# A change to a kernel

A Trainium2 kernel in Tile. Each change is traced through the code before it is run; then its result is given, and at the end why.

## The inputs

From the reference program:

~~~python
D_MODEL = 1024
BATCH = 1
SEQ = 512
DEPTH = 1
CTX_LEN = 256
GRID_W = 64
A_HEADS = 4
A_DK = 128
A_DV = 128
A_KW = A_HEADS * A_DK
A_VW = A_HEADS * A_DV
A_CHUNK = 64
B_WIDTH = 512
HYENA_ORDER = 2
HYENA_SHORT = 3
HYENA_EMB = 33
HYENA_BANDS = (HYENA_EMB - 1) // 2
HYENA_FFN = 64
HYENA_FAST_DECAY = 0.3
HYENA_SLOW_DECAY = 1.5
HYENA_TARGET = 1e-2
HYENA_SHIFT = 0.05
HYENA_L1_EPS = 1e-6
D_FF = 2816
N_MOD = 9
RMS_EPS = 1e-6
COL_V = 0
COL_FFW = COL_V + A_VW
COL_FBW = COL_FFW + A_KW
COL_Q = COL_FBW + A_KW
COL_G = COL_Q + A_KW
COL_HY = COL_G + A_VW
COL_MERGE = COL_HY + 3 * B_WIDTH
IN_COLS = COL_MERGE + 2 * D_MODEL
kernel_name = 'hgrn2_hyena_macaron_dit_layer'
_drawn_inputs = setup_inputs
def setup_inputs(seed: int = 0) -> dict:
    key = jax.random.key(seed)
    ks = jax.random.split(key, 32)
    nrm = jax.random.normal
    f32 = jnp.float32
    d = D_MODEL
    return {
        'x': nrm(ks[0], (BATCH, SEQ, d), f32),
        'c': nrm(ks[1], (BATCH, d), f32),
        'ctx': nrm(ks[2], (BATCH, CTX_LEN, d), f32),
        'c_ctx': nrm(ks[3], (d,), f32),
        'mod_w': nrm(ks[4], (DEPTH, d, N_MOD * d), f32) * d ** -0.5,
        'mod_b': nrm(ks[5], (DEPTH, N_MOD * d), f32) * 0.01,
        'ffn_w_gate': nrm(ks[6], (DEPTH, 2, d, D_FF), f32) * d ** -0.5,
        'ffn_w_up': nrm(ks[7], (DEPTH, 2, d, D_FF), f32) * d ** -0.5,
        'ffn_w_down': nrm(ks[8], (DEPTH, 2, D_FF, d), f32) * D_FF ** -0.5,
        'w_in': nrm(ks[9], (DEPTH, d, IN_COLS), f32) * d ** -0.5,
        'hgrn_lb_logits': nrm(ks[10], (DEPTH + 1, 2, A_KW), f32) * 0.1,
        'hgrn_norm_w': 1.0 + 0.1 * nrm(ks[11], (DEPTH, A_DV), f32),
        'hyena_conv_w': nrm(ks[12], (DEPTH, HYENA_SHORT, 3 * B_WIDTH), f32) * HYENA_SHORT ** -0.5,
        'hyena_conv_b': nrm(ks[13], (DEPTH, 3 * B_WIDTH), f32) * 0.01,
        'hyena_w1': nrm(ks[14], (DEPTH, HYENA_EMB, HYENA_FFN), f32) * HYENA_EMB ** -0.5,
        'hyena_b1': nrm(ks[15], (DEPTH, HYENA_FFN), f32) * 0.1,
        'hyena_freq1': 1.0 + 0.1 * nrm(ks[16], (DEPTH, HYENA_FFN), f32),
        'hyena_w2': nrm(ks[17], (DEPTH, HYENA_FFN, HYENA_FFN), f32) * HYENA_FFN ** -0.5,
        'hyena_b2': nrm(ks[18], (DEPTH, HYENA_FFN), f32) * 0.1,
        'hyena_freq2': 1.0 + 0.1 * nrm(ks[19], (DEPTH, HYENA_FFN), f32),
        'hyena_w3': nrm(ks[20], (DEPTH, HYENA_FFN, HYENA_ORDER * 2 * B_WIDTH), f32) * HYENA_FFN ** -0.5,
        'hyena_bias': nrm(ks[21], (DEPTH, HYENA_ORDER, B_WIDTH), f32),
        'w_proj_a': nrm(ks[22], (DEPTH, A_VW, d), f32) * A_VW ** -0.5,
        'w_proj_b': nrm(ks[23], (DEPTH, B_WIDTH, d), f32) * B_WIDTH ** -0.5,
        'w_out': nrm(ks[24], (DEPTH, d, d), f32) * d ** -0.5,
        'final_norm_w': 1.0 + 0.1 * nrm(ks[25], (d,), f32),
    }
def setup_inputs(seed=0):
    import zlib
    import numpy as np
    out = dict(_drawn_inputs(seed))
    spreads = {}
    factors = {'ctx': 26.515,
     'c_ctx': 8.0,
     'mod_b': 3.46,
     'hgrn_lb_logits': 21.868,
     'hgrn_norm_w': 2.971,
     'hyena_conv_b': 8.0,
     'hyena_freq1': 6.401,
     'hyena_freq2': 29.19}
    for name, (base, spread) in spreads.items():
        noise = np.random.default_rng([zlib.crc32(name.encode()), seed]).standard_normal(out[name].shape)
        drawn = base * np.exp(spread * noise) if base else spread * noise
        out[name] = __import__('jax').numpy.asarray(drawn.astype(out[name].dtype))
    for name, factor in factors.items():
        out[name] = (out[name] * factor).astype(out[name].dtype)
    return out
~~~

## The kernel

This version passes the check below. Parts that the changes do not touch are left out, as marked.

~~~python
import math
from contextlib import ExitStack
import numpy as np
import concourse.bass as bass
import concourse.tile as tile
from concourse import mybir
from concourse._compat import with_exitstack
F32 = mybir.dt.float32
F32R = mybir.dt.float32r
BF16 = mybir.dt.bfloat16
U8 = mybir.dt.uint8
AF = mybir.ActivationFunctionType
ALU = mybir.AluOpType
PSUM = bass.MemoryType.PSUM
DRAM = bass.MemoryType.DRAM
P = 128
L = 512
C = 256
T = L + C
D = 1024
KT = D // P
FT = 22
NH = 4
GROUPS = ((0, 8), (8, 15), (15, 22))
EPS = 1e-6
GRID_W = 64
EMB = 33
TWO_PI_A = 6.28125
TWO_PI_B = 2.0 * math.pi - 6.28125
MAGIC = 12582912.0
PI_IN = 3.1415925
MT_FFW, MT_FBW, MT_Q, MT_G, MT_HY, MT_MA, MT_MB = 4, 8, 12, 16, 20, 32, 40
S_MODB, S_LB, S_NW, S_CW, S_CB, S_FNW = 0, 72, 88, 89, 125, 137
S_COLS = 145
class Clock:
    def __init__(self):
        self.pe = 0.0
        self.vec = 0.0
    def step(self, cost):
        pe, vec = cost
        self.pe += pe
        if vec:
            self.vec = max(self.vec, self.pe) + vec
    def fill(self, filler):
        c = next(filler, None)
        if c is None:
            return False
        self.pe += c[0]
        self.vec = max(self.vec, self.pe - c[0]) + c[1]
        return True
    def run(self, chains, filler, start, width=1, slack=0.6):
        todo, live = list(enumerate(chains)), []
# ... lines 53 to 66 left out
def layer_kernel(ctx: ExitStack, tc: tile.TileContext, a: dict, out: bass.AP):
    nc = tc.nc
    V, A, G, PE = nc.vector, nc.scalar, nc.gpsimd, nc.tensor
    const = ctx.enter_context(tc.tile_pool(name="const", bufs=1))
    wp = ctx.enter_context(tc.tile_pool(name="wp", bufs=1))
    mx = ctx.enter_context(tc.tile_pool(name="mx", bufs=1))
    psp = ctx.enter_context(tc.tile_pool(name="psp", bufs=1, space=PSUM))
    dr = ctx.enter_context(tc.tile_pool(name="dr", bufs=1, space=DRAM))
    def ps(name):
        return psp.tile([P, 512], F32, tag="ps", name=name, bufs=8)
    def c8(name, dims, dt=F32):
        return mx.tile([P] + dims, dt, tag="c8", name=name, bufs=8)
    def c4(name, dims, dt=F32):
        return mx.tile([P] + dims, dt, tag="c4", name=name, bufs=8)
    def c2(name, dims, dt=F32):
        return mx.tile([P] + dims, dt, tag="c2", name=name, bufs=15)
    def c1(name, dims, dt=F32):
        return mx.tile([P] + dims, dt, tag="c1", name=name, bufs=8)
    def load(dst, src):
        nc.sync.dma_start(out=dst, in_=src)
    def store(dst, src):
        nc.sync.dma_start(out=dst, in_=src)
    def split(hi, lo, x):
        A.copy(hi, x)
        V.tensor_tensor(out=lo, in0=x, in1=hi.bitcast(F32), op=ALU.subtract)
    def raw_tile(name):
        return wp.tile([P, 1024], F32, tag="wraw", name=name, bufs=3)
    RING, ONE8, TWO4 = range(3)
    hold = lambda x, kinds: [y + (k,) for y, k in zip(x, kinds)]
    plan = []
    for g, (f0, f1) in enumerate(GROUPS):
        plan += [(a[w][0, ft], 1024) for ft in range(f0, f1) for w in ("wg", "wu")]
        down = [(a["wd"][0, dm, :, f0 * P:f1 * P], (f1 - f0) * P) for dm in range(KT)]
        plan += hold(down, [ONE8] * 3 + [RING] * 5) + down[3:6] if g == len(GROUPS) - 1 else down
    plan += [None] * 52
    plan += [(a["w_pa"][i], 1024) for i in range(4)]
    plan += hold([(a["w_out"][dm], 1024) for dm in range(KT)], [ONE8] * 2 + [TWO4] * 4 + [RING] * 2)
    for g, (f0, f1) in enumerate(GROUPS):
        gu = [(a[w][1, ft], 1024) for ft in range(f0, f1) for w in ("wg", "wu")]
# ... lines 106 to 116 left out
    def allowed(f):
        if f[0] == "z":
            return f[1] == 0 or (state["conv"] and f[1] - state["heads"] < 3)
        if f[0] == "pb":
            return ("z", 3, 1) in state["done"] and state["heads"] > 1
        return True
# ... lines 123 to 138 left out
    def prefetch(ahead=2):
        while wstate["next"] < len(plan) and len(wstate["held"]) < ahead:
            src, cols, *kind = plan[wstate["next"]] or choose()
            wstate["next"] += 1
            raw = raw_tile("wraw")
            load(raw[:, :cols], src)
            if kind == [ONE8]:
                both = c8("wkeep", [2, 1024], F32R)
                hi, lo = both[:, 0], both[:, 1]
            elif kind == [TWO4]:
                hi, lo = (c4("wkeep", [1024], F32R) for _ in range(2))
            else:
                hi = wp.tile([P, 1024], F32R, tag="whi", name="whi", bufs=3)
                lo = wp.tile([P, 1024], F32R, tag="wlo", name="wlo", bufs=3)
            split(hi[:, :cols], lo[:, :cols], raw[:, :cols])
            wstate["held"].append((hi, lo))
    def weights(ahead=2):
        prefetch(max(ahead, 1))
        return wstate["held"].pop(0)
    def mm3(outs, whi, wlo, xs, first, last):
        for o, (xhi, xlo) in zip(outs, xs):
            PE.matmul(o, whi, xhi, start=first, stop=False)
            PE.matmul(o, whi, xlo, start=False, stop=False)
        for o, (xhi, xlo) in zip(outs, xs):
            PE.matmul(o, wlo, xhi, start=False, stop=last)
    sm = const.tile([P, S_COLS], F32, name="sm")
    load(sm, a["smalls"])
    cT = const.tile([P, KT, 2], F32, name="cT")
    load(cT, a["cT"])
    cvr = mx.tile([1, 2 * D], F32, tag="c8", name="cvr", bufs=8)
    load(cvr, a["cvec"])
    pe_r = const.tile([P, 4, 8], F32, name="pe_r")
    load(pe_r, a["pos_r"])
    pe_c = c1("pe_c", [4, 64])
    load(pe_c, a["pos_c"])
    ident = const.tile([P, P], F32, name="ident")
    load(ident, a["ident"])
    ones = const.tile([P, P], F32, name="ones")
    V.memset(ones, 1.0)
    eps_t = const.tile([P, 1], F32, name="eps_t")
    V.memset(eps_t, EPS)
    m_lat = const.tile([P, 72], F32, name="m_lat")
    m_ctx = const.tile([P, 40], F32, name="m_ctx")
    h2s = const.tile([64, 516], F32, name="h2s")
    sm64 = const.tile([64, 68], F32, name="sm64")
    masks = const.tile([P, 7, P], U8, name="masks")
    nhi = const.tile([P, KT, L], F32R, name="nhi")
    nlo = const.tile([P, KT, L], F32R, name="nlo")
    h_dram = dr.tile([P, KT, L], F32, name="h_dram")
    k_dram = dr.tile([2, 2, 2, P, 4 * 256], F32, name="k_dram")
    x1_dram = dr.tile([4, P, 512], F32, name="x1_dram")
    x2_dram = dr.tile([4, P, L], F32, name="x2_dram")
    th_dram = dr.tile([16, P, L], F32, name="th_dram")
    oa_dram = dr.tile([NH, P, L], F32, name="oa_dram")
    sg_dram = dr.tile([NH, P, L], F32, name="sg_dram")
    hl = [c8("hl", [4, L]) for _ in range(2)]
    hc = c8("hc", [KT, C])
    for i in range(2):
        load(hl[i], a["xT"][:, 4 * i:4 * i + 4])
    load(hc, a["ctxT"])
    lbt = const.tile([P, 6, 8], F32, name="lbt")
    l0, l1 = sm[:, S_LB:S_LB + 8], sm[:, S_LB + 8:S_LB + 16]
    V.tensor_tensor(out=lbt[:, 0], in0=l0, in1=l1, op=ALU.max)
    V.tensor_tensor(out=lbt[:, 1], in0=l0, in1=lbt[:, 0], op=ALU.subtract)
    V.tensor_tensor(out=lbt[:, 2], in0=l1, in1=lbt[:, 0], op=ALU.subtract)
    A.activation(lbt[:, 1:3], lbt[:, 1:3], AF.Exp)
    V.tensor_tensor(out=lbt[:, 3], in0=lbt[:, 1], in1=lbt[:, 2], op=ALU.add)
    V.reciprocal(out=lbt[:, 3], in_=lbt[:, 3])
    V.tensor_tensor(out=lbt[:, 0], in0=lbt[:, 1], in1=lbt[:, 3], op=ALU.mult)
    V.tensor_scalar(out=lbt[:, 4], in0=lbt[:, 0], scalar1=-0.5, scalar2=0.5, op0=ALU.mult, op1=ALU.add)
    V.tensor_scalar(out=lbt[:, 5], in0=lbt[:, 0], scalar1=0.5, scalar2=0.5, op0=ALU.mult, op1=ALU.add)
    lb_c1, lb_c0 = lbt[:, 4], lbt[:, 5]
    lb_n1 = const.tile([P, 8], F32, name="lb_n1")
    V.tensor_scalar_mul(out=lb_n1, in0=lb_c1, scalar1=-1.0)
    A.activation(cT, cT, AF.Silu)
    cvb = c8("cvb", [2, D])
    for i in range(4):
        p_ = ps("ps_cv")
        PE.matmul(p_, ones[0:1, :], cvr[:, i * 512:i * 512 + 512], start=True, stop=True)
        A.activation(cvb[:, i // 2, (i % 2) * 512:(i % 2) * 512 + 512], p_, AF.Silu)
    junk = c8("junk", [2048])
    def mod_tile(j, dm, both, alloc=None):
        raw = alloc("wmod", [1024]) if alloc else raw_tile("wmod")
        load(raw, a["mod_w"][j * 8 + dm])
        col = j * 8 + dm
        for i, m in enumerate((m_lat, m_ctx) if both else (m_lat,)):
            V.scalar_tensor_tensor(out=junk[:, 0:1024], in0=raw, scalar=1.0, in1=cvb[:, i], op0=ALU.mult, op1=ALU.mult,
                                   accum_out=m[:, col:col + 1])
    def mod_fin(j, both):
        cs = slice(j * 8, j * 8 + 8)
        for m in (m_lat, m_ctx) if both else (m_lat,):
            V.tensor_tensor(out=m[:, cs], in0=m[:, cs], in1=sm[:, S_MODB + j * 8:S_MODB + j * 8 + 8], op=ALU.add)
            if j in (1, 4, 7):
                V.tensor_scalar_add(out=m[:, cs], in0=m[:, cs], scalar1=1.0)
            if j in (2, 5, 8):
                V.tensor_scalar_mul(out=m[:, cs], in0=m[:, cs], scalar1=0.5)
    def mod_steps():
        for j in range(2, 9):
            for dm in range(8):
                mod_tile(j, dm, j < 5)
                if dm == 7:
                    mod_fin(j, j < 5)
                yield
    def hk(hs, kt):
        return hs[kt // 4][:, kt % 4] if isinstance(hs, list) else hs[:, kt]
    def sq_add(acc, x, kt, alloc, n, eng=None):
        if kt == 0:
            A.activation(acc, x, AF.Square)
            return
        t = alloc("sq", [n])
        A.activation(t, x, AF.Square)
        if eng is G:
            G.tensor_tensor(out=acc, in0=acc, in1=t, op=ALU.add)
        else:
            V.tensor_tensor(out=acc, in0=acc, in1=t, op=ALU.add)
    def rstd_steps(acc, n, name, res):
        k = n // P
        p_ = ps("ps_sum")
        for c in range(k):
            PE.matmul(p_[:, c:c + 1], acc[:, c * P:c * P + P], ones[:, 0:1], start=True, stop=True)
        rr = const.tile([P, 4], F32, tag="rr", name="rr", bufs=2)
        A.activation(rr[:, 0:k], p_[:, 0:k], AF.Sqrt, bias=eps_t, scale=1.0 / D)
        V.reciprocal(out=rr[:, 0:k], in_=rr[:, 0:k])
        dg = c2("dg", [4, P])
        for c in range(k):
            V.tensor_scalar_mul(out=dg[:, c], in0=ident, scalar1=rr[:, c:c + 1])
        yield
        pr = ps("ps_rb")
        for c in range(k):
            PE.matmul(pr[:, c * P:c * P + P], ones, dg[:, c], start=True, stop=True)
        r = (c2 if n > 256 else c1)(name, [n])
        A.copy(r, pr[:, 0:n])
        res.append(r)
        yield
    def modulate(hs, r, s, ohi, olo, m, js, jm, alloc, on_pool=False):
        n = s.stop - s.start
        for kt in range(KT):
            cs = m[:, jm * 8 + kt:jm * 8 + kt + 1]
            ch = m[:, js * 8 + kt:js * 8 + kt + 1]
            t = alloc("mt", [n])
            if on_pool:
                G.tensor_tensor(out=t, in0=hk(hs, kt)[:, s], in1=r, op=ALU.mult)
                A.activation(t, t, AF.Identity, bias=ch, scale=cs)
                A.copy(ohi[:, kt, s], t)
                G.tensor_tensor(out=olo[:, kt, s], in0=t, in1=ohi[:, kt, s].bitcast(F32), op=ALU.subtract)
            else:
                V.scalar_tensor_tensor(out=t, in0=hk(hs, kt)[:, s], scalar=cs, in1=r, op0=ALU.mult, op1=ALU.mult)
                A.activation(ohi[:, kt, s], t, AF.Identity, bias=ch)
                V.scalar_tensor_tensor(out=olo[:, kt, s], in0=t, scalar=ch, in1=ohi[:, kt, s].bitcast(F32),
                                       op0=ALU.add, op1=ALU.subtract)
            yield
    def norm_steps(acc, hs, s, ohi, olo, m, js, jm, alloc, on_pool=False):
        res = []
        yield from rstd_steps(acc, s.stop - s.start, "r", res)
        yield from modulate(hs, res[0], s, ohi, olo, m, js, jm, alloc, on_pool)
    def adv(gen, n=1):
        for _ in range(n):
            next(gen, None)
    LS, CS_ = slice(0, L), slice(0, C)
    def gate_up(ws, xs, pss):
        whi, wlo = ws
        for kt in range(KT):
            ks = slice(kt * P, kt * P + P)
            mm3(pss, whi[:, ks], wlo[:, ks], [(hi[:, kt, s], lo[:, kt, s]) for hi, lo, s in xs], kt == 0, kt == KT - 1)
    def hidden(pg, pu, n, alloc, alloc2):
        sg = alloc("sg", [n])
        md = alloc("md", [n])
        mid = alloc2("mid", [2, n], F32R)
        A.activation(sg, pg, AF.Silu)
        V.tensor_tensor(out=md, in0=pu, in1=sg, op=ALU.mult)
        split(mid[:, 0], mid[:, 1], md)
        return mid
    def down(ws, mids, outs):
        whi, wlo = ws
        nf = len(mids)
        for i in range(nf):
            ks = slice(i * P, i * P + P)
            mm3(outs, whi[:, ks], wlo[:, ks], mids[i], i == 0, i == nf - 1)
    def residual(hs, dm, s, p_, m, jg):
        x = hk(hs, dm)[:, s]
        V.scalar_tensor_tensor(out=x, in0=p_, scalar=m[:, jg * 8 + dm:jg * 8 + dm + 1], in1=x, op0=ALU.mult, op1=ALU.add)
    chi = c8("chi", [KT, C], F32R)
    clo = c8("clo", [KT, C], F32R)
    acc = c2("acc", [L])
    accc = c1("accc", [C])
    for kt in range(KT):
        v3 = hk(hl, kt).rearrange("p (r w) -> p r w", w=GRID_W)
        if kt < 4:
            e = pe_r[:, kt, :].unsqueeze(2).broadcast_to([P, 8, GRID_W])
        else:
            e = pe_c[:, kt - 4, :].unsqueeze(1).broadcast_to([P, 8, GRID_W])
        V.tensor_tensor(out=v3, in0=v3, in1=e, op=ALU.add)
        sq_add(acc, hk(hl, kt), kt, c2, L, G)
    for kt in range(KT):
        sq_add(accc, hc[:, kt], kt, c1, C, G)
    rl, rx = [], []
    stats = [rstd_steps(acc, L, "r", rl), rstd_steps(accc, C, "rc", rx)]
    pm1 = [ps("ps_m1") for _ in range(2)]
    for i in range(8):
        mod_tile(0, i, True, c4)
        raw = c4("wmod1", [1024])
        load(raw, a["mod_w1"][i])
        for q in range(2):
            PE.matmul(pm1[q][0:2, :], cT[:, i], raw[:, q * 512:q * 512 + 512], start=i == 0, stop=i == 7)
        if i >= 6:
            adv(stats[0])
            adv(stats[1])
    mrow = mx.tile([2, D], F32, tag="c8", name="mrow", bufs=8)
    for q in range(2):
        A.copy(mrow[:, q * 512:q * 512 + 512], pm1[q][0:2, :])
    prefetch()
    p_ = ps("ps_mt")
    for dm in range(8):
        PE.matmul(p_[:, 2 * dm:2 * dm + 2], mrow[:, dm * P:dm * P + P], ident[0:2, 0:2], start=True, stop=True)
    pv = p_[:, 0:16].rearrange("p (d i) -> p d i", i=2)
    V.tensor_copy(m_lat[:, 8:16], pv[:, :, 0])
    V.tensor_copy(m_ctx[:, 8:16], pv[:, :, 1])
    mod_fin(1, True)
    mod_fin(0, True)
    g1 = modulate(hl, rl[0], LS, nhi, nlo, m_lat, 0, 1, c2)
    g2 = modulate(hc, rx[0], CS_, chi, clo, m_ctx, 0, 1, c1, True)
    for _ in range(KT):
        adv(g1)
        adv(g2)
    def filter_net():
        mf = raw_tile("mf")
        load(mf[:, 0:896], a["masks"])
        V.tensor_copy(masks.rearrange("p l s -> p (l s)"), mf[:, 0:896])
        load(sm64, a["smalls64"])
        zw = raw_tile("zw")
        load(zw[0:EMB, 0:512], a["zT"])
        load(zw[0:EMB, 512:576], a["hy_w1"])
        yield
        def sine_layer(dst, p_, b, fr):
            u, kk = junk[0:64, 1024:1536], junk[0:64, 1536:2048]
            V.tensor_scalar(out=u, in0=p_[:64, :], scalar1=b, scalar2=fr, op0=ALU.add, op1=ALU.mult)
            V.tensor_scalar(out=kk, in0=u, scalar1=1.0 / (2.0 * math.pi), scalar2=MAGIC, op0=ALU.mult, op1=ALU.add)
            V.tensor_scalar_sub(out=kk, in0=kk, scalar1=MAGIC)
            V.scalar_tensor_tensor(out=u, in0=kk, scalar=-TWO_PI_A, in1=u, op0=ALU.mult, op1=ALU.add)
            V.scalar_tensor_tensor(out=u, in0=kk, scalar=-TWO_PI_B, in1=u, op0=ALU.mult, op1=ALU.add)
            V.tensor_scalar(out=u, in0=u, scalar1=PI_IN, scalar2=-PI_IN, op0=ALU.min, op1=ALU.max)
            A.activation(dst, u, AF.Sin)
        p1 = ps("ps_f1")
        PE.matmul(p1[:64, :], zw[0:EMB, 512:576], zw[0:EMB, 0:512], start=True, stop=True)
        h1 = raw_tile("h1")[0:64, 0:512]
        sine_layer(h1, p1, sm64[:, 64:65], sm64[:, 65:66])
        yield
        p2 = ps("ps_f2")
        PE.matmul(p2[:64, :], sm64[:, 0:64], h1, start=True, stop=True)
        V.memset(h2s[:, 0:1], 0.0)
        sine_layer(h2s[:, 1:513], p2, sm64[:, 66:67], sm64[:, 67:68])
        yield
    def background():
        mods = mod_steps()
        for _ in filter_net():
            yield
            adv(mods)
            yield
            adv(mods)
            yield
        yield from mods
    bg = background()
    lat_x, ctx_x = (nhi, nlo, LS), (chi, clo, CS_)
    for gi, (f0, f1) in enumerate(GROUPS):
        ml, mc = [], []
        for ft in range(f0, f1):
            pss = []
            for _ in range(2):
                pl, pc = ps("ps_gl"), ps("ps_gc")
                gate_up(weights(), [lat_x, ctx_x], [pl, pc[:, 0:C]])
                pss.append((pl, pc[:, 0:C]))
            ml.append(hidden(pss[0][0], pss[1][0], L, c2, c4))
            mc.append(hidden(pss[0][1], pss[1][1], C, c1, c2))
            adv(bg, 1 if ft < 3 else 3)
        lx = [[(x[:, 0], x[:, 1])] for x in ml]
        cx = [[(x[:, 0], x[:, 1])] for x in mc]
        if gi < len(GROUPS) - 1:
            for dm in range(KT):
                pl, pc = ps("ps_dl"), ps("ps_dc")
                down(weights(), [x + y for x, y in zip(lx, cx)], [pl, pc[:, 0:C]])
                residual(hl, dm, LS, pl, m_lat, 2)
                residual(hc, dm, CS_, pc[:, 0:C], m_ctx, 2)
            continue
        for _ in bg:
            pass
        acc = c2("acc", [L])
        kept = []
        for dm in range(KT):
            pl = ps("ps_dl")
            kept.append(weights(min(2, KT - dm)))
            down(kept[dm], lx, [pl])
            residual(hl, dm, LS, pl, m_lat, 2)
            sq_add(acc, hk(hl, dm), dm, c2, L)
            store(h_dram[:, dm], hk(hl, dm))
        accc = c1("accc", [C])
        nl = norm_steps(acc, hl, LS, nhi, nlo, m_lat, 3, 4, c2)
        for n, dm in enumerate((6, 7, 0, 1, 2, 3, 4, 5)):
            pc = ps("ps_dc")
            prefetch(1 if n == 0 else 2)
            down(weights() if n >= 5 else kept[dm], cx, [pc[:, 0:C]])
            if n >= 1:
                adv(nl, 1 if n < 3 else 2)
# ... lines 441 to 443 left out
    deferred = []
    def flush(all_=False):
        for d in list(deferred):
            d[0] -= 1
            if d[0] <= 0 or all_:
                deferred.remove(d)
                d[1]()
    PU = 8 * 3 * 0.2158
# ... lines 452 to 460 left out
                vts["ps"] = [ps("ps_v") for _ in range(6)]
# ... lines 462 to 494 left out
        xs = [lat_x, ctx_x] if kind == "z" and f[2] < 2 else [lat_x]
        pss = [ps("ps_w")] + [ps("ps_wc")[:, 0:C] for _ in xs[1:]]
        whi, wlo = weights()
        cost = PU / 2 if len(xs) == 1 else PU * 0.77
        for kt in range(KT):
# ... lines 500 to 503 left out
        pc = pss[0]
# ... lines 505 to 560 left out
    def fill_all():
        for _ in range(52):
            prefetch()
            f = chosen.pop(0)
            for c in fill_tile(f):
                yield c
                flush()
            state["done"].add(f)
        flush(True)
    fill = fill_all()
    ck = Clock()
    def need(f):
        while f not in state["done"]:
            ck.fill(fill)
        flush(True)
# ... lines 576 to 578 left out
    def context_norm():
        yield 0.0, 8.0
        for _ in norm_steps(accc, hc, CS_, chi, clo, m_ctx, 3, 4, c1):
            yield 0.2, 1.2
    fhi = c8("fhi", [4, 2, 256], F32R)
    flo = c8("flo", [4, 2, 256], F32R)
    for i in range(4):
        raw = raw_tile("traw")
        load(raw[:, 0:512], a["dft"][i].rearrange("p j f -> p (j f)"))
        split(fhi[:, i].rearrange("p j f -> p (j f)"), flo[:, i].rearrange("p j f -> p (j f)"), raw[:, 0:512])
    def ftab(par, cs, j, f):
        s = slice(f * P, f * P + P)
        return fhi[:, par * 2 + cs, j, s], flo[:, par * 2 + cs, j, s]
    def filters():
        def operands(hh, o):
            cs = slice(hh * 256, hh * 256 + 256)
            w3 = mx.tile([64, 2, 256], F32, tag="c2", name="w3", bufs=15)
            load(w3, a["hy_w3"][:, 2 * o:2 * o + 2, cs])
            hyb = c1("hyb", [256])
            load(hyb, a["hy_bias"][o, cs].partition_broadcast(P))
            wl = mx.tile([1, 256], F32, tag="c1", name="wl", bufs=8)
            load(wl, a["win_last"][:, cs])
            return w3, hyb, wl
        def window(hh, q4):
            win = c2("win", [2, 256])
            load(win, a["win"][hh, q4])
            return win
# ... lines 606 to 609 left out
        for u, (hh, o) in enumerate(units):
# ... lines 611 to 646 left out
                la = mx.tile([1, 256], F32, tag="c1", name="la", bufs=8)
# ... lines 648 to 682 left out
    for i in range(2):
        raw = raw_tile("traw")
        load(raw[:, 0:512], a["dft"][4 + i].rearrange("p j f -> p (j f)"))
        split(ihi[:, i].rearrange("p j f -> p (j f)"), ilo[:, i].rearrange("p j f -> p (j f)"), raw[:, 0:512])
    def itab(par, cs, j, s):
        if par == 0:
            return ihi[:, cs, j, s], ilo[:, cs, j, s]
        return fhi[:, 2 + cs, j, s], flo[:, 2 + cs, j, s]
# ... lines 691 to 769 left out
    def view(tl, off, dims):
        return bass.AP(tensor=tl.tensor, offset=tl.offset + off, ap=[tl.ap[0]] + [list(d) for d in dims])
    oa = {}
    def head(hd):
        hs = slice(hd * P, hd * P + P)
        F, KR, q_ = (heads[hd][k] for k in ("F", "KR", "q"))
        vt = lambda c: vts["v"][c // 2][:, c % 2, hs]
        QA = c4("QA", [2, L])
# ... lines 778 to 780 left out
        V.tensor_tensor(out=kd, in0=KR[:, 0, 0:L], in1=KR[:, 1, 0:L], op=ALU.add)
        yield 0.0, 2.0
        sc = c2("sc", [4, P])
        p_ = ps("ps_s")
# ... lines 785 to 787 left out
        V.tensor_tensor(out=sc, in0=p_.rearrange("p (c t) -> p c t", c=4),
                        in1=ident.unsqueeze(1).broadcast_to([P, 4, P]), op=ALU.mult)
        tcur, nb = F, T
        def merged(lv):
            b = 1 << lv
            km = c2("km", [L])
            A.copy(km.rearrange("p (j h i) -> p j h i", h=2, i=b),
                   view(KR, 0, ([2 * b, L // (2 * b)], [T + b, 2], [1, b])))
            return km
# ... lines 797 to 830 left out
        for its in items[::-1]:
# ... lines 832 to 839 left out
        S = [St[:, 0], St[:, 1]]
        p_ = ps("ps_s0")
# ... lines 842 to 862 left out
        ssq = const.tile([P, 4], F32, tag="ssq", name="ssq", bufs=2)
# ... lines 864 to 866 left out
        A.activation(ssq, ssq, AF.Sqrt, bias=eps_t, scale=1.0 / P)
        V.reciprocal(out=ssq, in_=ssq)
        on = c2("on", [4, P])
# ... lines 870 to 877 left out
        V.scalar_tensor_tensor(out=g_, in0=pt, scalar=sm[:, S_NW:S_NW + 1], in1=g_, op0=ALU.mult, op1=ALU.mult)
# ... lines 879 to 894 left out
    for _ in fill:
        pass
    ysp = [[c8("ysp", [4, L], F32R) for _ in range(2)] for _ in range(2)]
    for i in range(4):
        whi, wlo = weights()
        for k2 in range(2):
# ... lines 901 to 909 left out
            split(ysp[0][dm // 4][:, dm % 4], ysp[1][dm // 4][:, dm % 4], th)
    hn = [c8("hn", [4, L]) for _ in range(2)]
    HS = (slice(0, 256), slice(256, 512))
    accs, kept = [], []
    for half, s in enumerate(HS):
        ac = c1("ach", [256])
        accs.append(ac)
        n0 = norm_steps(accs[0], hn, HS[0], nhi, nlo, m_lat, 6, 7, c1)
        for n, dm in enumerate(range(KT) if half == 0 else (6, 7, 0, 1, 2, 3, 4, 5)):
            if half == 0:
                kept.append(weights(min(2, KT - dm)))
            elif n >= 4:
                prefetch(2 if n < 6 else 4)
# ... lines 923 to 936 left out
    early, kept = [], []
    adv(n0, 8)
    n1 = norm_steps(accs[1], hn, HS[1], nhi, nlo, m_lat, 6, 7, c1)
    for i in range(4):
        early.append(ps("ps_e1"))
        kept.append(weights(4 - i))
        gate_up(kept[i], [(nhi, nlo, HS[0])], [early[i][:, HS[0]]])
        adv(n1, 1 if i < 2 else 8)
    for kt in range(KT):
        ks = slice(kt * P, kt * P + P)
        for i in range(4):
            mm3([early[i][:, HS[1]]], kept[i][0][:, ks], kept[i][1][:, ks], [(nhi[:, kt, HS[1]], nlo[:, kt, HS[1]])],
                kt == 0, kt == KT - 1)
    for gi, (f0, f1) in enumerate(GROUPS):
        ml = []
        for ft in range(f0, f1):
            if ft < 2:
                pss = early[2 * ft:2 * ft + 2]
            else:
                pss = []
                for _ in range(2):
                    pl = ps("ps_gl")
# ... lines 959 to 968 left out
        accs, kept = [], []
        def finish(half):
            s = HS[half]
            r = []
            yield from rstd_steps(accs[half], 256, "r", r)
            for dm in range(KT):
                t = c1("fo", [256])
                V.scalar_tensor_tensor(out=t, in0=hk(hn, dm)[:, s], scalar=sm[:, S_FNW + dm:S_FNW + dm + 1], in1=r[0],
                                       op0=ALU.mult, op1=ALU.mult)
                load(out[dm, :, s], t)
                yield
        for half, s in enumerate(HS):
            ac = c1("ach", [256])
            accs.append(ac)
            hx = [[(x[:, 0, s], x[:, 1, s])] for x in ml]
            fin = finish(0)
            for n, dm in enumerate(range(KT) if half == 0 else (6, 7, 0, 1, 2, 3, 4, 5)):
                pl = ps("ps_dl")
                if half == 0:
# ... lines 988 to 994 left out
        for _ in finish(1):
# ... lines 996 to 1022 left out
    ac = np.arange(GRID_W, dtype=f32)[:, None] * omega
# ... lines 1024 to 1027 left out
    masks = np.stack([(x >> l) == 1 for l in range(7)], axis=1).astype(f32)
# ... lines 1029 to 1033 left out
def _arrays(i):
    i = {k: np.asarray(v) for k, v in i.items()}
    def fmaj(w):
        n = w.shape[-1] // 128
        return w.reshape(-1, 128, n, 128).transpose(2, 1, 0, 3).reshape(n, 128, -1)
# ... lines 1039 to 1047 left out
    smalls64 = np.concatenate([
        i["hyena_w2"][0], i["hyena_b1"][0][:, None], i["hyena_freq1"][0][:, None],
        i["hyena_b2"][0][:, None], i["hyena_freq2"][0][:, None]], axis=1)
    d = {
        "xT": i["x"][0].T.reshape(8, 128, 512).transpose(1, 0, 2),
        "ctxT": i["ctx"][0].T.reshape(8, 128, 256).transpose(1, 0, 2),
        "cvec": np.stack([i["c"][0], i["c_ctx"]]).reshape(1, 2048),
        "cT": np.stack([i["c"][0], i["c_ctx"]]).reshape(2, 8, 128).transpose(2, 1, 0),
        "mod_w1": i["mod_w"][0][:, 1024:2048].reshape(8, 128, 1024),
        "smalls": smalls, "smalls64": smalls64,
        "mod_w": i["mod_w"][0].T.reshape(72, 128, 1024),
        "wg": np.stack([fmaj(w) for w in i["ffn_w_gate"][0]]),
        "wu": np.stack([fmaj(w) for w in i["ffn_w_up"][0]]),
        "wd": np.stack([fmaj(w) for w in i["ffn_w_down"][0]]),
        "w_in": fmaj(w_in),
# ... lines 1063 to 1072 left out
def _build(arrays):
    import concourse.bacc as bacc
    nc = bacc.Bacc("TRN2", target_bir_lowering=False, num_devices=1)
    aps = {k: nc.dram_tensor(f"in_{k}", v.shape, mybir.dt.from_np(v.dtype), kind="ExternalInput").ap()
           for k, v in arrays.items()}
    out = nc.dram_tensor("out_T", (8, 128, 512), F32, kind="ExternalOutput").ap()
    with tile.TileContext(nc, schedule_with_timeline_sim=True) as tc:
        layer_kernel(tc, aps, out)
    return nc
def kernel(**inputs):
    from concourse.bass_utils import run_bass_kernel_spmd
    arrays = _arrays(inputs)
    nc = _build(arrays)
    r = run_bass_kernel_spmd(nc, [{f"in_{k}": v for k, v in arrays.items()}], core_ids=[0])
    o = np.asarray(r.results[0]["out_T"]).reshape(1024, 512)
    return np.ascontiguousarray(o.T)[None]
~~~

## The check

Each version is built for the chip and then run in the instruction-level simulator with its race detector on. The run must end, and the outputs must be finite and agree with the reference within bounds. A version can fail by a data race, a semaphore race, a deadlock, NaN or inf, wrong values, a read of memory that it has not written, or a refusal by the build. The simulator fills memory that was never written with NaN and refuses most reads of bytes that still belong to an earlier tile. Tile gives a tile its slot at its first write; tiles of one tag take their slots in the order in which the code first writes them, while other ready work may be reordered; a deadlock over slots is found when the kernel is built.

## Change 1, to the kernel above

~~~diff
--- before.py
+++ after.py
@@ -95,7 +95,8 @@
     hold = lambda x, kinds: [y + (k,) for y, k in zip(x, kinds)]
     plan = []
     for g, (f0, f1) in enumerate(GROUPS):
-        plan += [(a[w][0, ft], 1024) for ft in range(f0, f1) for w in ("wg", "wu")]
+        gu = [(a[w][0, ft], 1024) for ft in range(f0, f1) for w in ("wg", "wu")]
+        plan += hold(gu[:4], [RING] * 3 + [TWO4]) + gu[4:] if g == 0 else gu
         down = [(a["wd"][0, dm, :, f0 * P:f1 * P], (f1 - f0) * P) for dm in range(KT)]
         plan += hold(down, [ONE8] * 3 + [RING] * 5) + down[3:6] if g == len(GROUPS) - 1 else down
     plan += [None] * 52
@@ -163,11 +164,9 @@
             PE.matmul(o, wlo, xhi, start=False, stop=last)
     sm = const.tile([P, S_COLS], F32, name="sm")
     load(sm, a["smalls"])
-    cT = const.tile([P, KT, 2], F32, name="cT")
+    cT = c1("cT", [KT, 2])
     load(cT, a["cT"])
-    cvr = mx.tile([1, 2 * D], F32, tag="c8", name="cvr", bufs=8)
-    load(cvr, a["cvec"])
-    pe_r = const.tile([P, 4, 8], F32, name="pe_r")
+    pe_r = c1("pe_r", [4, 8])
     load(pe_r, a["pos_r"])
     pe_c = c1("pe_c", [4, 64])
     load(pe_c, a["pos_c"])
@@ -175,6 +174,10 @@
     load(ident, a["ident"])
     ones = const.tile([P, P], F32, name="ones")
     V.memset(ones, 1.0)
+    pick = const.tile([P, 4, 4], F32, name="pick")
+    V.memset(pick, 0.0)
+    for c in range(4):
+        V.memset(pick[:, c, c:c + 1], 1.0)
     eps_t = const.tile([P, 1], F32, name="eps_t")
     V.memset(eps_t, EPS)
     m_lat = const.tile([P, 72], F32, name="m_lat")
@@ -195,73 +198,78 @@
     hc = c8("hc", [KT, C])
     for i in range(2):
         load(hl[i], a["xT"][:, 4 * i:4 * i + 4])
-    load(hc, a["ctxT"])
+    cvb = c8("cvb", [2, D])
+    load(cvb, a["cvec"].partition_broadcast(P))
+    A.activation(cT, cT, AF.Silu)
+    A.activation(cvb, cvb, AF.Silu)
     lbt = const.tile([P, 6, 8], F32, name="lbt")
-    l0, l1 = sm[:, S_LB:S_LB + 8], sm[:, S_LB + 8:S_LB + 16]
-    V.tensor_tensor(out=lbt[:, 0], in0=l0, in1=l1, op=ALU.max)
-    V.tensor_tensor(out=lbt[:, 1], in0=l0, in1=lbt[:, 0], op=ALU.subtract)
-    V.tensor_tensor(out=lbt[:, 2], in0=l1, in1=lbt[:, 0], op=ALU.subtract)
-    A.activation(lbt[:, 1:3], lbt[:, 1:3], AF.Exp)
-    V.tensor_tensor(out=lbt[:, 3], in0=lbt[:, 1], in1=lbt[:, 2], op=ALU.add)
-    V.reciprocal(out=lbt[:, 3], in_=lbt[:, 3])
-    V.tensor_tensor(out=lbt[:, 0], in0=lbt[:, 1], in1=lbt[:, 3], op=ALU.mult)
-    V.tensor_scalar(out=lbt[:, 4], in0=lbt[:, 0], scalar1=-0.5, scalar2=0.5, op0=ALU.mult, op1=ALU.add)
-    V.tensor_scalar(out=lbt[:, 5], in0=lbt[:, 0], scalar1=0.5, scalar2=0.5, op0=ALU.mult, op1=ALU.add)
     lb_c1, lb_c0 = lbt[:, 4], lbt[:, 5]
     lb_n1 = const.tile([P, 8], F32, name="lb_n1")
-    V.tensor_scalar_mul(out=lb_n1, in0=lb_c1, scalar1=-1.0)
-    A.activation(cT, cT, AF.Silu)
-    cvb = c8("cvb", [2, D])
-    for i in range(4):
-        p_ = ps("ps_cv")
-        PE.matmul(p_, ones[0:1, :], cvr[:, i * 512:i * 512 + 512], start=True, stop=True)
-        A.activation(cvb[:, i // 2, (i % 2) * 512:(i % 2) * 512 + 512], p_, AF.Silu)
+    def recurrence_bounds():
+        l0, l1 = sm[:, S_LB:S_LB + 8], sm[:, S_LB + 8:S_LB + 16]
+        V.tensor_tensor(out=lbt[:, 0], in0=l0, in1=l1, op=ALU.max)
+        V.tensor_tensor(out=lbt[:, 1], in0=l0, in1=lbt[:, 0], op=ALU.subtract)
+        V.tensor_tensor(out=lbt[:, 2], in0=l1, in1=lbt[:, 0], op=ALU.subtract)
+        tc.keep_in_program_order(A.activation(lbt[:, 1:3], lbt[:, 1:3], AF.Exp))
+        V.tensor_tensor(out=lbt[:, 3], in0=lbt[:, 1], in1=lbt[:, 2], op=ALU.add)
+        V.reciprocal(out=lbt[:, 3], in_=lbt[:, 3])
+        V.tensor_tensor(out=lbt[:, 0], in0=lbt[:, 1], in1=lbt[:, 3], op=ALU.mult)
+        V.tensor_scalar(out=lbt[:, 4], in0=lbt[:, 0], scalar1=-0.5, scalar2=0.5, op0=ALU.mult, op1=ALU.add)
+        V.tensor_scalar(out=lbt[:, 5], in0=lbt[:, 0], scalar1=0.5, scalar2=0.5, op0=ALU.mult, op1=ALU.add)
+        V.tensor_scalar_mul(out=lb_n1, in0=lb_c1, scalar1=-1.0)
     junk = c8("junk", [2048])
-    def mod_tile(j, dm, both, alloc=None):
-        raw = alloc("wmod", [1024]) if alloc else raw_tile("wmod")
-        load(raw, a["mod_w"][j * 8 + dm])
-        col = j * 8 + dm
-        for i, m in enumerate((m_lat, m_ctx) if both else (m_lat,)):
-            V.scalar_tensor_tensor(out=junk[:, 0:1024], in0=raw, scalar=1.0, in1=cvb[:, i], op0=ALU.mult, op1=ALU.mult,
-                                   accum_out=m[:, col:col + 1])
-    def mod_fin(j, both):
-        cs = slice(j * 8, j * 8 + 8)
-        for m in (m_lat, m_ctx) if both else (m_lat,):
-            V.tensor_tensor(out=m[:, cs], in0=m[:, cs], in1=sm[:, S_MODB + j * 8:S_MODB + j * 8 + 8], op=ALU.add)
-            if j in (1, 4, 7):
-                V.tensor_scalar_add(out=m[:, cs], in0=m[:, cs], scalar1=1.0)
-            if j in (2, 5, 8):
-                V.tensor_scalar_mul(out=m[:, cs], in0=m[:, cs], scalar1=0.5)
+    def dot(raw, i, res):
+        return V.scalar_tensor_tensor(out=junk[:, 0:1024], in0=raw, scalar=1.0, in1=cvb[:, i], op0=ALU.mult, op1=ALU.mult,
+                               accum_out=res)
     def mod_steps():
         for j in range(2, 9):
-            for dm in range(8):
-                mod_tile(j, dm, j < 5)
-                if dm == 7:
-                    mod_fin(j, j < 5)
+            ms = (m_lat, m_ctx) if j < 5 else (m_lat,)
+            for dm in range(0, KT, 2):
+                raw = c8("wmod", [2, 1024])
+                nc.gpsimd.dma_start(out=raw, in_=a["mod_w"][j * 8 + dm:j * 8 + dm + 2].rearrange("n p k -> p n k"))
                 yield
+                for k in range(2):
+                    for i, m in enumerate(ms):
+                        col = j * 8 + dm + k
+                        tc.keep_in_program_order(dot(raw[:, k], i, m[:, col:col + 1]))
+                if dm == KT - 2:
+                    cs = slice(j * 8, j * 8 + 8)
+                    for m in ms:
+                        V.tensor_tensor(out=m[:, cs], in0=m[:, cs], in1=sm[:, S_MODB + j * 8:S_MODB + j * 8 + 8],
+                                        op=ALU.add)
+                        if j in (4, 7):
+                            V.tensor_scalar_add(out=m[:, cs], in0=m[:, cs], scalar1=1.0)
+                        if j in (2, 5, 8):
+                            V.tensor_scalar_mul(out=m[:, cs], in0=m[:, cs], scalar1=0.5)
+    LS, CS_ = slice(0, L), slice(0, C)
     def hk(hs, kt):
         return hs[kt // 4][:, kt % 4] if isinstance(hs, list) else hs[:, kt]
-    def sq_add(acc, x, kt, alloc, n, eng=None):
-        if kt == 0:
-            A.activation(acc, x, AF.Square)
+    def sq_add(acc, x, n, alloc, cols):
+        if n == 0:
+            acc.append(alloc("acc", [cols]))
+            A.activation(acc[0], x, AF.Square)
             return
-        t = alloc("sq", [n])
+        t = alloc("sq", [cols])
         A.activation(t, x, AF.Square)
-        if eng is G:
-            G.tensor_tensor(out=acc, in0=acc, in1=t, op=ALU.add)
+        if n == KT - 1:
+            acc.append(t)
         else:
-            V.tensor_tensor(out=acc, in0=acc, in1=t, op=ALU.add)
+            V.tensor_tensor(out=acc[0], in0=acc[0], in1=t, op=ALU.add)
     def rstd_steps(acc, n, name, res):
         k = n // P
         p_ = ps("ps_sum")
-        for c in range(k):
-            PE.matmul(p_[:, c:c + 1], acc[:, c * P:c * P + P], ones[:, 0:1], start=True, stop=True)
+        parts = [(x, c) for x in acc for c in range(k)]
+        for n_, (x, c) in enumerate(parts):
+            PE.matmul(p_[:, 0:k], x[:, c * P:c * P + P], pick[:, c, 0:k], start=n_ == 0, stop=n_ == len(parts) - 1)
+        yield from rstd_of(p_, k, name, res)
+    def rstd_of(p_, k, name, res):
+        n = k * P
         rr = const.tile([P, 4], F32, tag="rr", name="rr", bufs=2)
         A.activation(rr[:, 0:k], p_[:, 0:k], AF.Sqrt, bias=eps_t, scale=1.0 / D)
         V.reciprocal(out=rr[:, 0:k], in_=rr[:, 0:k])
         dg = c2("dg", [4, P])
-        for c in range(k):
-            V.tensor_scalar_mul(out=dg[:, c], in0=ident, scalar1=rr[:, c:c + 1])
+        V.tensor_tensor(out=dg[:, 0:k], in0=ident.unsqueeze(1).broadcast_to([P, k, P]),
+                        in1=rr[:, 0:k].unsqueeze(2).broadcast_to([P, k, P]), op=ALU.mult)
         yield
         pr = ps("ps_rb")
         for c in range(k):
@@ -270,34 +278,25 @@
         A.copy(r, pr[:, 0:n])
         res.append(r)
         yield
-    def modulate(hs, r, s, ohi, olo, m, js, jm, alloc, on_pool=False):
-        n = s.stop - s.start
-        for kt in range(KT):
-            cs = m[:, jm * 8 + kt:jm * 8 + kt + 1]
-            ch = m[:, js * 8 + kt:js * 8 + kt + 1]
-            t = alloc("mt", [n])
-            if on_pool:
-                G.tensor_tensor(out=t, in0=hk(hs, kt)[:, s], in1=r, op=ALU.mult)
-                A.activation(t, t, AF.Identity, bias=ch, scale=cs)
-                A.copy(ohi[:, kt, s], t)
-                G.tensor_tensor(out=olo[:, kt, s], in0=t, in1=ohi[:, kt, s].bitcast(F32), op=ALU.subtract)
-            else:
-                V.scalar_tensor_tensor(out=t, in0=hk(hs, kt)[:, s], scalar=cs, in1=r, op0=ALU.mult, op1=ALU.mult)
-                A.activation(ohi[:, kt, s], t, AF.Identity, bias=ch)
-                V.scalar_tensor_tensor(out=olo[:, kt, s], in0=t, scalar=ch, in1=ohi[:, kt, s].bitcast(F32),
-                                       op0=ALU.add, op1=ALU.subtract)
-            yield
-    def norm_steps(acc, hs, s, ohi, olo, m, js, jm, alloc, on_pool=False):
+    def modulate(kt, hs, r, s, ohi, olo, ch, cs, alloc):
+        t = alloc("mt", [s.stop - s.start])
+        V.scalar_tensor_tensor(out=t, in0=hk(hs, kt)[:, s], scalar=cs, in1=r, op0=ALU.mult, op1=ALU.mult)
+        A.activation(ohi[:, kt, s], t, AF.Identity, bias=ch)
+        V.scalar_tensor_tensor(out=olo[:, kt, s], in0=t, scalar=ch, in1=ohi[:, kt, s].bitcast(F32),
+                               op0=ALU.add, op1=ALU.subtract)
+    def norm_steps(acc, hs, s, ohi, olo, m, js, jm, alloc):
         res = []
         yield from rstd_steps(acc, s.stop - s.start, "r", res)
-        yield from modulate(hs, res[0], s, ohi, olo, m, js, jm, alloc, on_pool)
+        for kt in range(KT):
+            ch, cs = (m[:, j * 8 + kt:j * 8 + kt + 1] for j in (js, jm))
+            modulate(kt, hs, res[0], s, ohi, olo, ch, cs, alloc)
+            yield
     def adv(gen, n=1):
         for _ in range(n):
             next(gen, None)
-    LS, CS_ = slice(0, L), slice(0, C)
-    def gate_up(ws, xs, pss):
+    def gate_up(ws, xs, pss, kts=range(KT)):
         whi, wlo = ws
-        for kt in range(KT):
+        for kt in kts:
             ks = slice(kt * P, kt * P + P)
             mm3(pss, whi[:, ks], wlo[:, ks], [(hi[:, kt, s], lo[:, kt, s]) for hi, lo, s in xs], kt == 0, kt == KT - 1)
     def hidden(pg, pu, n, alloc, alloc2):
@@ -319,53 +318,62 @@
         V.scalar_tensor_tensor(out=x, in0=p_, scalar=m[:, jg * 8 + dm:jg * 8 + dm + 1], in1=x, op0=ALU.mult, op1=ALU.add)
     chi = c8("chi", [KT, C], F32R)
     clo = c8("clo", [KT, C], F32R)
-    acc = c2("acc", [L])
-    accc = c1("accc", [C])
-    for kt in range(KT):
+    def moved(kt):
+        w0, w1 = c4("wm0", [1024]), c4("wm1", [1024])
+        load(w0, a["mod_w"][kt])
+        load(w1, a["mod_w1"][kt])
+        return w0, w1
+    mods = [moved(0)]
+    prefetch(2)
+    mods.append(moved(1))
+    prefetch(4)
+    mods.append(moved(2))
+    load(hc, a["ctxT"])
+    def grid(kt):
         v3 = hk(hl, kt).rearrange("p (r w) -> p r w", w=GRID_W)
         if kt < 4:
             e = pe_r[:, kt, :].unsqueeze(2).broadcast_to([P, 8, GRID_W])
         else:
             e = pe_c[:, kt - 4, :].unsqueeze(1).broadcast_to([P, 8, GRID_W])
         V.tensor_tensor(out=v3, in0=v3, in1=e, op=ALU.add)
-        sq_add(acc, hk(hl, kt), kt, c2, L, G)
-    for kt in range(KT):
-        sq_add(accc, hc[:, kt], kt, c1, C, G)
+    def squares(x, kts, alloc, n, eng):
+        acc = alloc("acc", [n])
+        for kt in kts:
+            t = acc if kt == kts[0] else alloc("sq", [n])
+            A.activation(t, hk(x, kt), AF.Square)
+            if t is not acc:
+                eng.tensor_tensor(out=acc, in0=acc, in1=t, op=ALU.add)
+        return acc
     rl, rx = [], []
-    stats = [rstd_steps(acc, L, "r", rl), rstd_steps(accc, C, "rc", rx)]
-    pm1 = [ps("ps_m1") for _ in range(2)]
-    for i in range(8):
-        mod_tile(0, i, True, c4)
-        raw = c4("wmod1", [1024])
-        load(raw, a["mod_w1"][i])
-        for q in range(2):
-            PE.matmul(pm1[q][0:2, :], cT[:, i], raw[:, q * 512:q * 512 + 512], start=i == 0, stop=i == 7)
-        if i >= 6:
-            adv(stats[0])
-            adv(stats[1])
-    mrow = mx.tile([2, D], F32, tag="c8", name="mrow", bufs=8)
-    for q in range(2):
-        A.copy(mrow[:, q * 512:q * 512 + 512], pm1[q][0:2, :])
-    prefetch()
-    p_ = ps("ps_mt")
-    for dm in range(8):
-        PE.matmul(p_[:, 2 * dm:2 * dm + 2], mrow[:, dm * P:dm * P + P], ident[0:2, 0:2], start=True, stop=True)
-    pv = p_[:, 0:16].rearrange("p (d i) -> p d i", i=2)
-    V.tensor_copy(m_lat[:, 8:16], pv[:, :, 0])
-    V.tensor_copy(m_ctx[:, 8:16], pv[:, :, 1])
-    mod_fin(1, True)
-    mod_fin(0, True)
-    g1 = modulate(hl, rl[0], LS, nhi, nlo, m_lat, 0, 1, c2)
-    g2 = modulate(hc, rx[0], CS_, chi, clo, m_ctx, 0, 1, c1, True)
-    for _ in range(KT):
-        adv(g1)
-        adv(g2)
+    acc = []
+    for kts, eng in ((range(4), G), (range(4, 8), V)):
+        for kt in kts:
+            grid(kt)
+        acc.append(squares(hl, kts, c2, L, eng))
+    for _ in rstd_steps(acc, L, "r", rl):
+        pass
+    m01 = c1("m01", [KT, 2, 2])
+    def first_norm(kt):
+        w0, w1 = mods.pop(0)
+        p_ = ps("ps_m1")
+        for i in range(KT):
+            PE.matmul(p_[:, 0:2], w1[:, i * P:i * P + P], cT[:, i], start=i == 0, stop=i == KT - 1)
+        for i in range(2):
+            dot(w0, i, m01[:, kt, 0, i:i + 1])
+        b0, b1 = (sm[:, S_MODB + 8 * j + kt:S_MODB + 8 * j + kt + 1] for j in range(2))
+        V.tensor_scalar_add(out=m01[:, kt, 0], in0=m01[:, kt, 0], scalar1=b0)
+        V.tensor_scalar(out=m01[:, kt, 1], in0=p_[:, 0:2], scalar1=b1, scalar2=1.0, op0=ALU.add, op1=ALU.add)
+        if kt + 3 < KT:
+            mods.append(moved(kt + 3))
+        modulate(kt, hl, rl[0], LS, nhi, nlo, m01[:, kt, 0, 0:1], m01[:, kt, 1, 0:1], c2)
     def filter_net():
-        mf = raw_tile("mf")
-        load(mf[:, 0:896], a["masks"])
-        V.tensor_copy(masks.rearrange("p l s -> p (l s)"), mf[:, 0:896])
+        mf = c8("mf", [896])
+        load(mf, a["masks"])
         load(sm64, a["smalls64"])
-        zw = raw_tile("zw")
+        yield
+        V.tensor_copy(masks.rearrange("p l s -> p (l s)"), mf)
+        yield
+        zw = c8("zw", [2048])
         load(zw[0:EMB, 0:512], a["zT"])
         load(zw[0:EMB, 512:576], a["hy_w1"])
         yield
@@ -380,8 +388,9 @@
             A.activation(dst, u, AF.Sin)
         p1 = ps("ps_f1")
         PE.matmul(p1[:64, :], zw[0:EMB, 512:576], zw[0:EMB, 0:512], start=True, stop=True)
-        h1 = raw_tile("h1")[0:64, 0:512]
+        h1 = zw[0:64, 1024:1536]
         sine_layer(h1, p1, sm64[:, 64:65], sm64[:, 65:66])
+        yield
         yield
         p2 = ps("ps_f2")
         PE.matmul(p2[:64, :], sm64[:, 0:64], h1, start=True, stop=True)
@@ -390,26 +399,53 @@
         yield
     def background():
         mods = mod_steps()
-        for _ in filter_net():
-            yield
+        for _ in range(5):
             adv(mods)
             yield
-            adv(mods)
-            yield
+        yield from filter_net()
         yield from mods
     bg = background()
     lat_x, ctx_x = (nhi, nlo, LS), (chi, clo, CS_)
     for gi, (f0, f1) in enumerate(GROUPS):
         ml, mc = [], []
+        first = []
+        if gi == 0:
+            kept = [weights(4 - i) for i in range(4)]
+            first_norm(0)
+            pl = [ps("ps_gl") for _ in range(4)]
+            for kt in range(KT):
+                if kt + 1 < KT:
+                    first_norm(kt + 1)
+                if kt == 3:
+                    accc = squares(hc, range(KT), c1, C, G)
+                if kt == 5:
+                    for _ in rstd_steps([accc], C, "rc", rx):
+                        pass
+                if kt >= 6:
+                    for k2 in range(4 * kt - 24, 4 * kt - 20):
+                        modulate(k2, hc, rx[0], CS_, chi, clo, m01[:, k2, 0, 1:2], m01[:, k2, 1, 1:2], c1)
+                for i in range(4):
+                    gate_up(kept[i], [lat_x], [pl[i]], (kt,))
+            pc = []
+            for i in range(4):
+                pc.append(ps("ps_gc")[:, 0:C])
+                gate_up(kept[i], [ctx_x], [pc[i]])
+                if i == 0:
+                    recurrence_bounds()
+            prefetch(2)
+            first = list(zip(pl, pc))
         for ft in range(f0, f1):
             pss = []
             for _ in range(2):
+                if first:
+                    pss.append(first.pop(0))
+                    continue
                 pl, pc = ps("ps_gl"), ps("ps_gc")
                 gate_up(weights(), [lat_x, ctx_x], [pl, pc[:, 0:C]])
                 pss.append((pl, pc[:, 0:C]))
+                adv(bg)
             ml.append(hidden(pss[0][0], pss[1][0], L, c2, c4))
             mc.append(hidden(pss[0][1], pss[1][1], C, c1, c2))
-            adv(bg, 1 if ft < 3 else 3)
         lx = [[(x[:, 0], x[:, 1])] for x in ml]
         cx = [[(x[:, 0], x[:, 1])] for x in mc]
         if gi < len(GROUPS) - 1:
@@ -418,10 +454,11 @@
                 down(weights(), [x + y for x, y in zip(lx, cx)], [pl, pc[:, 0:C]])
                 residual(hl, dm, LS, pl, m_lat, 2)
                 residual(hc, dm, CS_, pc[:, 0:C], m_ctx, 2)
+                adv(bg)
             continue
         for _ in bg:
             pass
-        acc = c2("acc", [L])
+        acc = []
         kept = []
         for dm in range(KT):
             pl = ps("ps_dl")
@@ -430,7 +467,7 @@
             residual(hl, dm, LS, pl, m_lat, 2)
             sq_add(acc, hk(hl, dm), dm, c2, L)
             store(h_dram[:, dm], hk(hl, dm))
-        accc = c1("accc", [C])
+        accc = []
         nl = norm_steps(acc, hl, LS, nhi, nlo, m_lat, 3, 4, c2)
         for n, dm in enumerate((6, 7, 0, 1, 2, 3, 4, 5)):
             pc = ps("ps_dc")
@@ -912,7 +949,7 @@
     HS = (slice(0, 256), slice(256, 512))
     accs, kept = [], []
     for half, s in enumerate(HS):
-        ac = c1("ach", [256])
+        ac = []
         accs.append(ac)
         n0 = norm_steps(accs[0], hn, HS[0], nhi, nlo, m_lat, 6, 7, c1)
         for n, dm in enumerate(range(KT) if half == 0 else (6, 7, 0, 1, 2, 3, 4, 5)):
@@ -943,10 +980,8 @@
         gate_up(kept[i], [(nhi, nlo, HS[0])], [early[i][:, HS[0]]])
         adv(n1, 1 if i < 2 else 8)
     for kt in range(KT):
-        ks = slice(kt * P, kt * P + P)
         for i in range(4):
-            mm3([early[i][:, HS[1]]], kept[i][0][:, ks], kept[i][1][:, ks], [(nhi[:, kt, HS[1]], nlo[:, kt, HS[1]])],
-                kt == 0, kt == KT - 1)
+            gate_up(kept[i], [(nhi, nlo, HS[1])], [early[i][:, HS[1]]], (kt,))
     for gi, (f0, f1) in enumerate(GROUPS):
         ml = []
         for ft in range(f0, f1):
@@ -975,10 +1010,10 @@
                 t = c1("fo", [256])
                 V.scalar_tensor_tensor(out=t, in0=hk(hn, dm)[:, s], scalar=sm[:, S_FNW + dm:S_FNW + dm + 1], in1=r[0],
                                        op0=ALU.mult, op1=ALU.mult)
-                load(out[dm, :, s], t)
+                store(out[dm, :, s], t)
                 yield
         for half, s in enumerate(HS):
-            ac = c1("ach", [256])
+            ac = []
             accs.append(ac)
             hx = [[(x[:, 0, s], x[:, 1, s])] for x in ml]
             fin = finish(0)
@@ -1051,9 +1086,9 @@
     d = {
         "xT": i["x"][0].T.reshape(8, 128, 512).transpose(1, 0, 2),
         "ctxT": i["ctx"][0].T.reshape(8, 128, 256).transpose(1, 0, 2),
-        "cvec": np.stack([i["c"][0], i["c_ctx"]]).reshape(1, 2048),
+        "cvec": np.stack([i["c"][0], i["c_ctx"]]),
         "cT": np.stack([i["c"][0], i["c_ctx"]]).reshape(2, 8, 128).transpose(2, 1, 0),
-        "mod_w1": i["mod_w"][0][:, 1024:2048].reshape(8, 128, 1024),
+        "mod_w1": fmaj(i["mod_w"][0][:, 1024:2048]),
         "smalls": smalls, "smalls64": smalls64,
         "mod_w": i["mod_w"][0].T.reshape(72, 128, 1024),
         "wg": np.stack([fmaj(w) for w in i["ffn_w_gate"][0]]),
~~~

### Trace

1. The hunks, in order.
   - Plan: the first four group-0 gate/up tiles get kinds RING×3 and TWO4.
   - `cT` and `pe_r` move to tag c1; `cvr` goes; const `pick` is new.
   - `cvb` (c8) is filled by a broadcast DMA; the bounds go into `recurrence_bounds`, with Exp under `tc.keep_in_program_order`.
   - `mod_steps` now takes c8 `wmod` pairs by a gpsimd DMA; the dots are under `keep_in_program_order`.
   - `sq_add`, `rstd_steps` and `modulate` change; acc becomes a list.
   - The prologue is rewritten: `moved` (c4), `first_norm`, `m01` (c1).
   - `filter_net` takes `mf` and `zw` from c8 instead of the wraw ring; `background` is reordered.
   - Group 0 interleaves four gate/up tiles; `adv(bg)` moves.
   - `store`, `cvec` and `mod_w1` layouts change.

2. Can tag c4 (8 slots) cycle in the prologue? `moved(0)` takes 2, `prefetch(2)` takes two ring pairs, `moved(1)` makes 4, `prefetch(4)` takes a third ring pair and one TWO4 pair, making 6, and `moved(2)` makes 8. `first_norm(0)` issues its matmuls on `w1` and dots on `w0` before `mods.append(moved(3))`, so slots 9 and 10 follow readers that come earlier. The trips kt=1..4 repeat this; at kt=5 `if kt + 3 < KT` stops it. The `mid` tiles come after `kept[3]`'s last read. Order holds. The whi/wlo ring holds exactly three until `prefetch(2)` after the context matmuls.

3. PSUM, 8 banks: one `ps_m1`, then four `ps_gl`, with `ps_m1`, `ps_sum` and `ps_rb` passing through the other four. Then four `ps_gc` with the four `pl` make 8, and `hidden` empties them before ft=2 asks for more. Groups interleave over kt but in different banks, so no `first_mm` of one clears another, as the Trainium skill's PSUM page requires.

4. Does `rstd_steps` sum right? `PE.matmul(p_[:, 0:k], x[:, ...], pick[:, c, 0:k], start=n_ == 0, ...)`: `pick[:, c, :]` is one only in column c, so chunk c adds into column c and zero elsewhere. One start for the group covers all k columns. The product of broadcasts for `dg` gives ident times rr per chunk, as before.

5. Is the first modulation right? `fmaj` gives mod_w1[n, p, (kblk, m)], so `w1[:, i*P:...]` is [k, m] and `cT[:, i]` is [k, 2]; output [m, 2] is the scale for latent and context. `cvb` from a [2, 1024] source fills [P, 2, 1024]. `m01[:, kt, 0, i]` is written by the dots, then biased; `m01[:, kt, 1]` from PSUM plus b1 plus 1. Each kt is written before `modulate(kt...)`; the context modulation at kt=6 uses k2 0..3, at kt=7 k2 4..7, with `first_norm(7)` run at kt=6. All written first.

6. Are acc lists consistent? `sq_add` appends at n=0 and at n=7, so two parts are summed. The generators read the list only when advanced. Lines 441–443, 923–936 and 988–994 are left out; the printed call `sq_add(acc, hk(hl, dm), dm, c2, L)` fits positionally.

7. Tag c1, 8 slots: cT, pe_r, pe_c, m01, accumulator, sq, rc, mt. The position tables free after `grid`. No trip needs more than 8 at once with an unissued reader.

8. Tag c8, 8 slots. By the time `bg` first advances (group 0, ft=2), the writes are: `hl` twice, `hc`, `cvb`, `junk`, `chi`, `clo`. That is 7. All are live: hl and hc are read by `residual`, chi and clo by each `gate_up` given `ctx_x` and rewritten by `context_norm`, cvb is read and junk written by each later dot. One slot is left for `wmod`, `mf` and `zw`.

9. Run `background`. Adv 1: `raw = c8("wmod", ...)`, DMA, yield: slot 8. Adv 2: the dots on wmod 1, then wmod 2 takes the slot. Adv 5: dots on wmod 4, then wmod 5 loaded, and `yield` returns before its dots. The loop `for _ in range(5)` ends there.

10. Adv 6 enters `yield from filter_net()`: `mf = c8("mf", [896])`; `load(mf, a["masks"])`. A ninth c8 tile is needed. Who releases one? Only wmod 5 can, and its readers are the dots that the code issues when `yield from mods` resumes, after all of filter_net: adv 6 load mf, adv 7 the masks copy, adv 8 zw, then the sine layers. The filter yields 6 times, so wmod 5's dots come at adv 12.

11. Can the scheduler lift wmod 5's dots ahead? They depend on the wmod DMA and cvb; their `junk[:, 0:1024]` is disjoint from the sine layer's 1024:2048. An unmarked instruction could go early. But the dots are `tc.keep_in_program_order(dot(...))`. The same call wraps one lone ACT instruction, the Exp, which would mean nothing if it only ordered marked instructions among each other; so it reads as holding an instruction behind an earlier one of its engine. Earlier on VectorE stands `V.tensor_copy(masks..., mf)`.

12. Cycle: the masks copy waits for the `mf` load; the load waits for a c8 slot; the slot waits for wmod 5's release; that waits for its dots; those are pinned behind earlier VectorE work, which likely waits for `mf` in turn. The sine layers and zw stand in the same chain. Does another c8 tile free meanwhile? chi, clo, hl, hc, cvb and junk all have later accesses, so none does.

13. Does the end of the mod stream meet the ONE8 `wkeep` tiles? bg needs 5 + 6 + 23 yields plus one, 35 advances; group 0 gives 12 + 8, group 1 14 + 8, in all 42. It would finish before group 2, so three wkeep beside hl, hc, chi and clo make 8. No clash there.

14. Weighing: arithmetic, layouts, PSUM and the other tags close. The c8 slot held by wmod 5 across filter_net, with the dots pinned behind work that likely waits for `mf`, is a wait cycle met in group 0 on every schedule that honours the pin. The only escape is a looser meaning of `keep_in_program_order`. The forecast is a deadlock over slots, found when the kernel is built.

Verdict before the run: it deadlocks (chance of passing: 22 in 100).

### Result

The version deadlocked.

~~~text
DeadlockException: Deadlock detected!
Tile mf_1068 (needed by I-1069, InstDMACopy from kernel.py::86) is waiting for a slot of tag 'c8' of pool 'mx' (bufs=8); all of that tag's slots are held by chi_115, clo_116, cvb_108, hc_105, hl_103, hl_104, junk_114, wmod_1010.
Tile whi_1420 (needed by I-1422, InstTensorCopy from kernel.py::90) is waiting for a slot of tag 'whi' (without tag= or offset=, a tile's tag is its name) of pool 'wp' (bufs=3); all of that tag's slots are held by whi_1219, whi_1284, whi_1354.
Tile wraw_1622 (needed by I-1623, InstDMACopy from kernel.py::86) is waiting for a slot of tag 'wraw' (without tag= or offset=, a tile's tag is its name) of pool 'wp' (bufs=3); all of that tag's slots are held by wraw_1418, wraw_1494, wraw_1558.
If the tiles on a line above must be live at the same time, raise bufs= for their tag or give some of them another tag.
  line 1120, in kernel: nc = _build(arrays)
  line 1114, in _build: with tile.TileContext(nc, schedule_with_timeline_sim=True) as tc:
~~~

## Trying a fix

Steps 9 to 12 found this fault: `mf_1068`, the DMA I-1069, waits on c8; `wmod_1010` is the fifth pair, beside the seven standing tiles. Its dots come after the masks copy in the code and are pinned by `keep_in_program_order`. The pair must be consumed before `filter_net` begins; the `wraw` line is likely a knock-on wait.

~~~diff
--- before.py
+++ after.py
@@ -399,10 +399,6 @@
         yield
     def background():
-        mods = mod_steps()
-        for _ in range(5):
-            adv(mods)
-            yield
+        yield from mod_steps()
         yield from filter_net()
-        yield from mods
     bg = background()
     lat_x, ctx_x = (nhi, nlo, LS), (chi, clo, CS_)
~~~

All 28 `wmod` pairs now have their dots issued before `mf` asks for a c8 slot, and `zw` follows the masks copy. The first four pairs still finish before the first residual. The stream needs 35 advances; groups 0 and 1 give 42, so `zw` is consumed before `wkeep` arrives. `masks` and `h2s` are needed only later. The main risk is a fault in the rewritten prologue or in left-out lines that the deadlock hid. Chance of passing: 83 in 100.

The patched version passed the check.

The pass confirms that issuing every pair's dots before `filter_net` starts closes the wait; the patched version was not run on a chip. It cures the fault and gives up the change's place for the filter after five advances, so the filter's c8 tiles now come after every `wmod` pair. Running `filter_net` first would likely also serve, untested. That `masks` and `h2s` are needed only later rests partly on left-out lines.

## Why change 1 failed

A slot is freed only after its tile's last reader, so when a tag has no other slot to give, a generator must not pause on a loaded tile whose readers are held, here by `tc.keep_in_program_order`, behind work that itself waits for that slot. Readers that the scheduler may lift ahead of that work do not close the wait. The rule comes from the code and the message. In the kernel before the change, the `wmod` of `mod_steps`, `mf` and `zw` came from `raw_tile`, and `mod_tile` read each tile in the step that loaded it.

On a chip. The build stops while the instructions are being ordered, so no program exists and nothing reaches a chip.

The trace in hindsight. The forecast of a deadlock was right. Steps 8 to 12 decided it. Step 11 inferred the meaning of `keep_in_program_order` from its use on the single Exp; the result agrees with that reading without stating it. Step 6 rested partly on left-out lines. The patched version keeps the rest of the change, so its pass also leaves the c4, PSUM and layout steps without a fault.

To carry over. When generators share one tag's slots, count at each hand-over whether the paused one still holds a loaded tile whose readers come only after the other generator's tiles. Check this above all where those readers are pinned to program order.
